# A change to a kernel

A Trainium2 kernel in raw Bass. Each change is traced through the code before it is run; then its result is given, and at the end why.

## The inputs

From the reference program:

~~~python
D_MODEL = 1024
BATCH = 1
SEQ = 512
DEPTH = 2
N_A_LAYERS = DEPTH // 2
N_B_LAYERS = DEPTH - N_A_LAYERS
A_HEADS = 8
A_HEAD_DIM = D_MODEL // A_HEADS
MOBA_BLOCK = 256
MOBA_TOPK = 3
MOBA_Q_CHUNK = 64
B_HEADS = 8
QK_NOPE_DIM = 128
QK_ROPE_DIM = 64
V_HEAD_DIM = D_MODEL // B_HEADS
Q_LORA_RANK = D_MODEL // 2
KV_LORA_RANK = D_MODEL // 4
MLA_Q_BLOCK = 128
D_FF = ((8 * D_MODEL // 3 + 255) // 256) * 256
ROPE_THETA = 10000.0
NORM_EPS = 1e-6
N_SUBLAYER_NORMS = 6
kernel_name = "yoco_moba_mla_macaron_sandwich"
_drawn_inputs = setup_inputs
def setup_inputs(seed: int = 0) -> dict:
    key = jax.random.key(seed)
    ks = jax.random.split(key, 20)
    def w(k, shape, fan_in):
        return jax.random.normal(k, shape, jnp.float32) * fan_in ** -0.5
    def gain(k, shape):
        return 1.0 + 0.02 * jax.random.normal(k, shape, jnp.float32)
    return {
        'x': jax.random.normal(ks[0], (BATCH, SEQ, D_MODEL), jnp.float32),
        'norm_gains': gain(ks[1], (DEPTH, N_SUBLAYER_NORMS, D_MODEL)),
        'ffn_w1': w(ks[2], (DEPTH, 2, D_MODEL, D_FF), D_MODEL),
        'ffn_w3': w(ks[3], (DEPTH, 2, D_MODEL, D_FF), D_MODEL),
        'ffn_w2': w(ks[4], (DEPTH, 2, D_FF, D_MODEL), D_FF),
        'moba_w_qkv': w(ks[5], (N_A_LAYERS, D_MODEL, 3 * A_HEADS * A_HEAD_DIM), D_MODEL),
        'moba_w_o': w(ks[6], (N_A_LAYERS, A_HEADS * A_HEAD_DIM, D_MODEL), A_HEADS * A_HEAD_DIM),
        'mla_w_dq': w(ks[7], (N_B_LAYERS, D_MODEL, Q_LORA_RANK), D_MODEL),
        'mla_q_norm': gain(ks[8], (N_B_LAYERS, Q_LORA_RANK)),
        'mla_w_uq': w(ks[9], (N_B_LAYERS, Q_LORA_RANK, B_HEADS * (QK_NOPE_DIM + QK_ROPE_DIM)), Q_LORA_RANK),
        'mla_w_o': w(ks[10], (N_B_LAYERS, B_HEADS * V_HEAD_DIM, D_MODEL), B_HEADS * V_HEAD_DIM),
        'kv_in_norm': gain(ks[11], (D_MODEL,)),
        'w_dkv_kr': w(ks[12], (D_MODEL, KV_LORA_RANK + QK_ROPE_DIM), D_MODEL),
        'kv_norm': gain(ks[13], (KV_LORA_RANK,)),
        'w_ukv': w(ks[14], (KV_LORA_RANK, B_HEADS * (QK_NOPE_DIM + V_HEAD_DIM)), KV_LORA_RANK),
    }
def setup_inputs(seed=0):
    import zlib
    import numpy as np
    out = dict(_drawn_inputs(seed))
    spreads = {}
    factors = {'mla_q_norm': 8.0, 'kv_in_norm': 5.434, 'kv_norm': 5.03}
    for name, (base, spread) in spreads.items():
        noise = np.random.default_rng([zlib.crc32(name.encode()), seed]).standard_normal(out[name].shape)
        drawn = base * np.exp(spread * noise) if base else spread * noise
        out[name] = jnp.asarray(drawn.astype(out[name].dtype))
    for name, factor in factors.items():
        out[name] = (out[name] * factor).astype(out[name].dtype)
    return out
~~~

## The kernel

This version passes the check below. Parts that the changes do not touch are left out, as marked.

~~~python
from contextlib import ExitStack
import concourse.bass as bass
from concourse import mybir
ALU = mybir.AluOpType
ACT = mybir.ActivationFunctionType
F32 = mybir.dt.float32
F32R = mybir.dt.float32r
AX_X = mybir.AxisListType.X
P = 128
SLOTS = 4
UT = 8
NEG = -3.0e38
def yoco_kernel(nc: bass.Bass, x, norm_gains, ffn_w1, ffn_w3, ffn_w2, moba_w_qkv, moba_w_o, mla_w_dq,
                mla_q_norm, mla_w_uq, mla_w_o, kv_in_norm, w_dkv_kr, kv_norm, w_ukv,
                rope_a, rope_r, out):
    _, S, D = x.shape
    L, _, _, FF = ffn_w1.shape
    KD = D // P
    KF = FF // P
    TS = S // P
    HEADS = moba_w_o.shape[1] // P
    QR = mla_w_dq.shape[2]
    KQ = QR // P
    KVR = kv_norm.shape[0]
    KK = KVR // P
# ... lines 26 to 31 left out
    DOWN = [min(UT, KF - s) for s in range(0, KF, UT)]
    ND = len(DOWN)
    assert KD == UT and KF == 22 and ND == 3 and TS == 4 and HEADS == 8 and ROPE == 64 and KQ == 4 and KK == 2
    FS, KH = 6, KD // 2
    FAST = KF - FS
# ... lines 37 to 49 stand in the diff
    R0 = [sum(results[:i]) for i in range(len(stages))]
    assert all(u % SLOTS == 0 for u in U0)
    FFN_STAGE = {0: 0, 2: 1, 4: 2, 6: 3}
# ... lines 53 to 57 left out
    for st in FFN_STAGE:
# ... lines 59 to 65 left out
    (N_PRE0, N_F0, N_PRE1, N_MOBA, N_PRE2, N_F1, N_PRE3, N_CKV, N_F2, N_PRE4, N_CQ, N_MLA, N_PRE5, N_F3) = range(14)
    POST_FFN, POST_WO = (N_F0, N_F1, N_F2, N_F3), (N_MOBA, N_MLA)
    TAIL = [TAIL_FFN if n in POST_FFN else TAIL_WO if n in POST_WO else () for n in range(14)]
    LAST = [len(tail) for tail in TAIL]
# ... lines 70 to 76 left out
    EV0 = [sum(2 if i in POST_FFN + POST_WO else 1 for i in range(n)) for n in range(15)]
# ... lines 78 to 92 left out
    def gain(layer, s, k):
        return (layer * 6 + s) * KD + k
# ... lines 95 to 98 left out
    with ExitStack() as ctx:
# ... lines 100 to 115 left out
        raw = sb("raw", [P, SLOTS, UT, P])
        wh = sb("wh", [P, SLOTS, UT, P], F32R)
        wl = sb("wl", [P, SLOTS, UT, P], F32R)
# ... lines 119 to 123 left out
        Rb = sb("Rb", [P, S])
        sumsq = sb("sumsq", [P, S])
        usum = at("usum", [P, 4, HALF], F32, rb_at)
        T = [sb(f"tmp{i}", [P, S]) for i in range(4)]
# ... lines 128 to 130 left out
        ident = sb("ident", [P, P])
# ... lines 132 to 171 left out
        ckT = over("ckT", [P, 2, KK, S], F32R)
# ... lines 173 to 181 left out
        oM = (at("oM_hi", [P, HEADS, S], F32R, xg_base), at("oM_lo", [P, HEADS, S], F32R, oT_at + 4 * HEADS * S))
# ... lines 183 to 190 left out
        acc = [ctx.enter_context(nc.psum_tensor(f"acc{i}", [P, S], F32)) for i in range(4)]
# ... lines 192 to 197 left out
        def square_buf(n, i):
            if n == N_CQ:
                return (cosR, sinR, prob[:, 0:S])[i - 1]
            return T[0] if n in POST_FFN else T[(i - 1) % 3]
        def vT_bank(n):
            return acc[3] if n else aux
        def tail_banks(n, e):
            if n in POST_FFN:
                return ((acc[2], acc[3]), (sco[1], sco[2]))[e]
            return ((acc[2], acc[3], acc[0], acc[1]), (sco[1], sco[2], acc[2], acc[3]))[e]
# ... lines 208 to 214 stand in the diff
        wo_bank = (acc[0], acc[1], sco[1], sco[2])
        def sem(name):
            return ctx.enter_context(nc.semaphore(name))
        raw_full = [sem(f"raw_full{i}") for i in range(SLOTS)]
# ... lines 219 to 226 left out
        w_lo = sem("w_lo")
        unit_done = sem("unit_done")
        head_psum = sem("head_psum")
        half_psum = sem("half_psum")
        evacuated = sem("evacuated")
# ... lines 232 to 245 left out
        var_psum = sem("var_psum")
# ... lines 247 to 249 left out
        r_ready = sem("r_ready")
# ... lines 251 to 268 left out
        table_ready = sem("table_ready")
        swapped = sem("swapped")
        roped = sem("roped")
# ... lines 272 to 277 stand in the diff
        softmax_step = sem("softmax_step")
        nmx_ready = sem("nmx_ready")
        exp_ready = sem("exp_ready")
# ... lines 281 to 288 left out
        cq_lo = sem("cq_lo")
# ... lines 290 to 294 left out
        def f32(ap):
            return ap.bitcast(F32)
# ... lines 297 to 306 left out
        def tile_banks(j):
            return acc[j], duo[j][:].rearrange("p (a s) -> p a s", s=HALF)
        def x_quarters():
            return ((slice(0, KH), half(0)), (slice(KH, KH + 2), half(0)), (slice(KH + 2, KD), half(0)),
                    (slice(KH, KD), half(1)))
        def out_part(i):
# ... lines 313 to 338 stand in the diff
                if isinstance(u, int) and u < SLOTS:
                    return
                sp.wait_ge(w_lo, u - SLOTS + 1)
            def load(slot, j, src):
                n, w = src.shape[1], src.shape[2]
                sp.dma_start(raw[:, slot, j:j + n, 0:w], src).then_inc(raw_full[slot], 16)
# ... lines 345 to 348 left out
            def ffn(st, layer, i):
# ... lines 350 to 355 left out
                if st == 0:
                    load_x(0)
                    for a, w in enumerate((w1, w3)):
                        sp.dma_start(raw[:, a, 0:KH], w[:, 0:KH, 0:P]).then_inc(first_in[a], 16)
# ... lines 360 to 373 left out
                def read(w):
                    sp.wait_ge(w_lo, w + 2)
# ... lines 376 to 391 left out
            def shared_kv():
                dkv = kpn(w_dkv_kr)
                plain(KV_U0, dkv, range(0, KVR, P))
                for part in range(2):
                    u = KV_U0 + KK + part
                    slot_free(u)
                    sp.dma_start(raw[:, u % SLOTS, 0:UT // 2, 0:ROPE],
                                 dkv[:, part * UT // 2:(part + 1) * UT // 2, KVR:KVR + ROPE]
                                 ).then_inc(raw_full[u % SLOTS], 16)
            def load_x(e):
                for c in range(HT * e, HT * (e + 1)):
                    sp.dma_start(xin[:, c], x[0, c * P:(c + 1) * P]).then_inc(x_in[c], 16)
            ffn(0, 0, 0)
            qkv = kpn(moba_w_qkv[0])
            plain(U0[1], qkv, [HEADS * P * a + P * h for h in range(HEADS) for a in range(3)])
            plain(U0[1] + 3 * HEADS, kpn(moba_w_o[0]), range(0, D, P))
            ffn(2, 0, 1)
# ... lines 409 to 415 stand in the diff
                    sp.dma_start(raw[:, u % SLOTS, 0:KQ, c:c + ROPE], uq[:, :, src:src + ROPE]
                                 ).then_inc(raw_full[u % SLOTS], 16)
                u += 1
                for h in (2 * g, 2 * g + 1):
# ... lines 420 to 426 stand in the diff
            ov = out[0].rearrange("(e c p) d -> p e c d", p=P, c=HT)
            for q in range(KD // 2):
                sp.wait_ge(copied_act, q + 1)
                sp.dma_start(ov[:, 0, :, 2 * P * q:2 * P * (q + 1)], xout[:, 0, :, 2 * P * q:2 * P * (q + 1)]
                             ).then_inc(stored, 16)
            for i in range(4):
                sp.wait_ge(copied_dve, i + 1)
                c, cols = out_part(i)
                sp.dma_start(ov[:, 1, c, cols], xout[:, 1, c, cols]).then_inc(stored, 16)
            sp.wait_ge(stored, 16 * KD)
        @block.gpsimd
        def _(pool):
            g = nc.gpsimd
            g.memset(ident[:], 0.0).then_inc(const_ready, 1)
# ... lines 441 to 444 left out
            def rsqrt(ev, cols=slice(0, TS)):
                pool.wait_ge(var_ready, ev + 1)
                g.tensor_tensor(rtok[:, cols], var[:, cols], neghalf[:, cols], ALU.pow).then_inc(rtok_ready, 1)
# ... lines 448 to 472 left out
            pool.wait_ge(cq_lo, KK + 3)
# ... lines 474 to 482 left out
        def _(act):
            s = nc.scalar
            COPY, SQUARE, EXP, SILU = ACT.Copy, ACT.Square, ACT.Exp, ACT.Silu
# ... lines 486 to 492 left out
            def split(u):
                if u < NU:
                    split_hi(u % SLOTS, units[u][0], u, landed[u])
# ... lines 496 to 531 left out
            def x_update(t, n, g_post, u, gcol, n_pre):
                last = LAST[n] - 1
# ... lines 534 to 557 left out
            def ffn(st, n_post, g_pre, g_post, kv=None):
# ... lines 559 to 609 left out
                def x_part(i):
                    ks, cols = x_quarters()[i]
# ... lines 612 to 710 left out
            def v_split(n):
                act.wait_ge(vT_psum, n + 1)
                s.activation(values_of(n)[0], vT_bank(n)[:].rearrange("p (t d) -> p t d", d=P), COPY
                             ).then_inc(v_hi, 1)
            def out_proj(u, n, g_post):
                for m in range(TAIL_WO[0]):
                    if m:
                        split(u + m + SLOTS)
                    else:
                        v = u + SLOTS
                        act.wait_ge(raw_full[v % SLOTS], landed[v])
                        act.wait_ge(unit_done, u + 1)
                        for k, signal in ((0, wo_hi), (KH, w_hi)):
                            s.activation(wh[:, v % SLOTS, k:k + KH], raw[:, v % SLOTS, k:k + KH], COPY
                                         ).then_inc(signal, 1)
                    act.wait_ge(unit_done, u + m + 1)
                    square(n, m, wo_bank[m][:])
                    y_tile(m, wo_bank[m], g_post)
# ... lines 729 to 828 left out
            for w in (KV_U0 + KK, KV_U0 + KK + 1):
                act.wait_ge(raw_full[w % SLOTS], landed[w])
                act.wait_ge(unit_done, w - SLOTS + 1)
                s.activation(wh[:, w % SLOTS, 0:UT // 2, 0:ROPE], raw[:, w % SLOTS, 0:UT // 2, 0:ROPE], COPY
                             ).then_inc(w_hi, 1)
            def kv_results():
                split(KV_U0 + 4)
                split(KV_U0 + 5)
                for i in range(KK):
                    act.wait_ge(evacuated, R0[KV_ST] + SLOTS + i + 1)
                    square(N_CKV, i, ck[:, i])
                act.wait_ge(evacuated, R0[KV_ST] + SLOTS + KK + 1)
                for i, o in ((ROPE, 0), (0, ROPE)):
                    s.activation(T[2][o:o + ROPE], T[1][i:i + ROPE], COPY).then_inc(kr_swapped, 1)
# ... lines 843 to 848 left out
            u, r = U0[5], R0[5]
            x_update(X_F2, N_F2, gain(1, 1, 0), u, gain(1, 2, 0), N_PRE4)
            for i in range(KK):
                s.activation(ckT[:, 0, i], ck[:, i], COPY).then_inc(cq_hi, 1)
            s.activation(key_hi, ck[:, KK], COPY).then_inc(cq_hi, 1)
            def cq_hi_of(m):
                act.wait_ge(unit_done, u + m + 1)
# ... lines 856 to 869 stand in the diff
            def rotated(gg, i):
                act.wait_ge(roped, 2 * HEADS + 2 + gg)
                part(qrT[ROPE * i:ROPE * (i + 1), i], T[3][ROPE * i:ROPE * (i + 1)])
            def direct(a, h, dst):
                act.wait_ge(*head_result(a, h))
                part(dst, att_banks[5][mla_rr[a, h]][:])
            direct("k", 0, kh[:, 0])
            probT_zeros()
# ... lines 878 to 888 stand in the diff
                turn = nxt and h % 2
                if h:
                    probT_split(n - 1, (0,))
                if turn:
# ... lines 893 to 902 left out
                if nxt:
                    direct("k", h + 1, kh[:, 0])
                if turn:
                    rotated((h + 1) // 2, 0)
                    rotated((h + 1) // 2, 1)
# ... lines 908 to 924 stand in the diff
            ffn(6, N_F3, gain(1, 4, 0), gain(1, 5, 0))
            act.wait_ge(sumsq_added, A0[N_F3] + SQUARES[N_F3] - 1)
            for e in range(2):
# ... lines 928 to 936 left out
            for i in range(4):
                act.wait_ge(x_psum, KD + KD // 2 + i + 1)
                c, cols = out_part(i)
                s.activation(xout[:, 1, c, cols], xt_bank[i][:], COPY).then_inc(copied_act, 1)
        @block.vector
        def _(dve):
            v = nc.vector
            def split_lo(slot, tiles, u):
                dve.wait_ge(w_hi, u + 1)
                v.tensor_tensor(wl[:, slot, 0:tiles], raw[:, slot, 0:tiles], f32(wh[:, slot, 0:tiles]),
                                ALU.subtract).then_inc(w_lo, 1)
            def split(u):
                if u < NU:
                    split_lo(u % SLOTS, units[u][0], u)
            def split_first(u, half_done):
# ... lines 952 to 956 left out
                v.tensor_tensor(wl[:, u, k], raw[:, u, k], f32(wh[:, u, k]), ALU.subtract
                                ).then_inc(w_lo if half_done else first_lo, 1)
# ... lines 959 to 967 left out
            def norm_var(n, e=0, cols=slice(0, TS)):
                dve.wait_ge(var_psum, EV0[n] + e + 1)
                row_sums(var[:, cols], e).then_inc(var_ready, 1)
            def row_sums(dst, e):
                return v.tensor_reduce(dst, norm_bank[e].rearrange("p (c k) -> p c k", c=dst.shape[1]), AX_X, ALU.add)
            def norm_factor(n):
                dve.wait_ge(r_psum, SPREAD0[n] + 1)
                v.tensor_copy(Rb[:], aux[:]).then_inc(r_ready, 1)
                dve.wait_ge(r_ready, EV0[n] + 1)
            def gated_split(t, nth, m, gcol, dst, cols):
                dve.wait_ge(xhi_ready, XG0[t] + nth + 1)
                v.scalar_tensor_tensor(out=dst[:, 1, m, cols], in0=xT[:, m, cols],
                                       scalar=gains[:, gcol + m:gcol + m + 1], in1=f32(dst[:, 0, m, cols]),
                                       op0=ALU.mult, op1=ALU.subtract).then_inc(xg_ready, 1)
            def post_var(n, e):
                norm_var(n, e, slice(HT * e, HT * (e + 1)))
            def x_group(t, n, e, group, groups, r_end):
# ... lines 985 to 994 left out
                last = group == len(groups) - 1
# ... lines 996 to 1052 left out
            def ffn(st, n_post, kv=None):
# ... lines 1054 to 1079 left out
                if kv is not None:
                    before, after = kv
# ... lines 1082 to 1132 left out
                def tile_lo(w, i, slot):
                    dve.wait_ge(w_hi, w + i + 1)
                    if i == 2:
                        cols = slice(2 * UT, 3 * UT + KH)
# ... lines 1137 to 1150 left out
                def x_part(i):
                    ks, cols = x_quarters()[i]
# ... lines 1153 to 1269 left out
            def v_split(n):
                dve.wait_ge(v_hi, n + 1)
                v_h, v_l = values_of(n)
                v.tensor_tensor(v_l, vT_bank(n)[:].rearrange("p (t d) -> p t d", d=P), f32(v_h),
                                ALU.subtract).then_inc(v_lo, 1)
            def out_proj(u, n):
                for m in range(TAIL_WO[0]):
                    if m:
                        split(u + m + SLOTS)
                        add_square(n, m)
                    else:
                        w, nth = u + SLOTS, POST_WO.index(n)
                        for k, high, count, signal in ((0, wo_hi, nth + 1, wo_lo), (KH, w_hi, w + 1, w_lo)):
                            dve.wait_ge(high, count)
                            v.tensor_tensor(wl[:, w % SLOTS, k:k + KH], raw[:, w % SLOTS, k:k + KH],
                                            f32(wh[:, w % SLOTS, k:k + KH]), ALU.subtract).then_inc(signal, 1)
# ... lines 1286 to 1388 left out
            for w in (KV_U0 + KK, KV_U0 + KK + 1):
                dve.wait_ge(w_hi, w + 1)
                v.tensor_tensor(wh[:, w % SLOTS, 0:UT // 2, ROPE:2 * ROPE], raw[:, w % SLOTS, 0:UT // 2, 0:ROPE],
                                f32(wh[:, w % SLOTS, 0:UT // 2, 0:ROPE]), ALU.subtract).then_inc(w_lo, 1)
            def kv_results():
                split(KV_U0 + 4)
                split(KV_U0 + 5)
                for m in range(KK):
                    dve.wait_ge(unit_done, KV_U0 + m + 1)
                    v.tensor_tensor(ck[:, m], sco[1 + m][:], Rb[:], ALU.mult).then_inc(evacuated, 1)
                dve.wait_ge(unit_done, KV_U0 + KK + 2)
                dve.wait_ge(hid_ready, KF * FFN_STAGE[KV_ST] + 2)
                v.tensor_tensor(T[1][:], sco[0][:], Rb[:], ALU.mult).then_inc(evacuated, 1)
# ... lines 1402 to 1405 left out
                v.tensor_tensor(T[3][:], T[1][:], T[2][:], ALU.add).then_inc(kr_summed, 1)
# ... lines 1407 to 1409 left out
                v.tensor_tensor(T[0][:], T[3][:], cosT[:], ALU.mult).then_inc(table_ready, 1)
# ... lines 1411 to 1413 left out
            def ck_scale():
                dve.wait_ge(r_psum, SPREAD0[N_CKV] + 1)
                for i in range(KK):
                    v.scalar_tensor_tensor(out=ck[:, i], in0=ck[:, i], scalar=gains[:, G_KV + i:G_KV + i + 1],
                                           in1=aux[:], op0=ALU.mult, op1=ALU.mult
                                           ).then_inc(r_ready if i == KK - 1 else table_ready, 1)
# ... lines 1420 to 1423 left out
            for i in range(KK):
                dve.wait_ge(cq_hi, i + 1)
                v.tensor_tensor(ckT[:, 1, i], ck[:, i], f32(ckT[:, 0, i]), ALU.subtract).then_inc(cq_lo, 1)
            dve.wait_ge(cq_hi, KK + 1)
            v.tensor_tensor(key_rest, ck[:, KK], f32(key_hi), ALU.subtract).then_inc(cq_lo, 1)
            dve.wait_ge(cq_lo, KK + 1)
            for i in range(2):
                v.tensor_scalar(key_lo[i], f32(key_rest), row_half[:, i:i + 1], None, ALU.mult).then_inc(cq_lo, 1)
            def cq_lo_of(m):
                dve.wait_ge(cq_hi, KK + 1 + m + 1)
                dve.wait_ge(sq_ready, SQ0[N_CQ] + m + 1)
# ... lines 1435 to 1457 stand in the diff
                rows, beside = slice(ROPE * i, ROPE * (i + 1)), slice(ROPE * (1 - i), ROPE * (2 - i))
                dve.wait_ge(part_hi, parts[0] + 1)
                v.tensor_tensor(qrT[beside, i], T[3][rows], f32(qrT[rows, i]), ALU.subtract).then_inc(part_lo, 1)
                parts[0] += 1
# ... lines 1462 to 1476 stand in the diff
                step(row_sums(var[:], 0))
                v.scalar_tensor_tensor(out=var[:], in0=xvar[:], scalar=EPS * QR / KVR, in1=var[:],
                                       op0=ALU.mult, op1=ALU.add).then_inc(var_ready, 1)
            def query_scale():
                dve.wait_ge(rtok_ready, RT0[N_CQ] + 1)
                v.tensor_scalar(qscale[:], rtok[:], B_SCALE * (QR / KVR) ** 0.5, None, ALU.mult).then_inc(r_ready, 1)
                dve.wait_ge(r_ready, EV0[N_CQ] + 1)
            for h in range(HEADS):
                nxt = h + 1 < HEADS
                n = HEADS + h
                turn = nxt and h % 2
# ... lines 1488 to 1498 left out
                if nxt and not early:
# ... lines 1500 to 1502 left out
                if nxt and not turn:
                    softmax_max(n, None if h else query_scale, lambda: direct("k", h + 1, kh))
                else:
# ... lines 1506 to 1520 stand in the diff
                if h and not turn:
# ... lines 1522 to 1532 stand in the diff
            ffn(6, N_F3)
            r_end = R0[6] + results[6]
# ... lines 1535 to 1539 left out
            dve.wait_ge(var_psum, EV0[N_F3] + 2)
            row_sums(var[:, HT:TS], 1).then_inc(var_ready, 1)
            dve.wait_ge(rtok_ready, RT0[N_F3] + 2)
            for i in range(4):
                dve.wait_ge(yt_psum, i + 1)
                dve.wait_ge(copied_act, KD // 2 + i + 1)
                c, cols = out_part(i)
                v.scalar_tensor_tensor(out=xout[:, 1, c, cols], in0=yt_bank[i][:], scalar=rtok[:, HT + c:HT + c + 1],
                                       in1=xout[:, 1, c, cols], op0=ALU.mult, op1=ALU.add).then_inc(copied_dve, 1)
        @block.tensor
        def _(pe):
# ... lines 1551 to 1565 left out
            def mean(n, e=0, cols=range(TS), parts=None):
# ... lines 1567 to 1569 left out
                if EV0[n]:
                    pe.wait_ge(r_ready, EV0[n])
# ... lines 1572 to 1589 left out
            def unit(u, dst, moving, n=UT, **kw):
                pe.wait_ge(w_lo, u + 1)
                tiles(dst, u % SLOTS, 0, n, moving, **kw).then_inc(unit_done, 1)
# ... lines 1593 to 1606 left out
            def quad(st, xg0, n_post, n_pre, between=None):
                u, r = U0[st], R0[st]
                def among(p, e):
                    def after(k):
                        first = e == 0
# ... lines 1612 to 1647 left out
            def ffn(st, xg0, n_last, n_pre, n_post, between=None):
# ... lines 1649 to 1709 left out
                def down(m, s, dst, cols=slice(0, S), before=None):
                    w = d0 + ND * m + s
                    pe.wait_ge(w_lo, w + 1)
                    return tiles(dst[:, cols], w % SLOTS, 0, DOWN[s], hidden(s, cols), start=s == 0,
                                 stop=s == ND - 1, before=before)
                for m in range(TAIL_FFN[0]):
                    if m < 4:
                        pe.wait_ge(hid_ready, KF * nth + KF - (m == 0))
                    else:
                        pe.wait_ge(evacuated, r0 + m - 3)
                    for s in range(ND):
                        def late(k, s=s):
                            if UT * s + k in hid0:
                                pe.wait_ge(hid_lo, hid0[UT * s + k])
                        down(m, s, acc[m % 4], before=late if m == 0 else None).then_inc(unit_done, 1)
                a, b = TAIL_FFN
                banks = [tail_banks(n_post, e) for e in range(2)]
                pe.wait_ge(evacuated, r0 + a - 3)
                for s in range(ND - 1):
                    down(a, s, banks[0][0], half(0))
                    down(a, s, banks[1][0], half(1)).then_inc(unit_done, 1)
                down(a, ND - 1, banks[0][0], half(0)).then_inc(half_psum, 1)
                pe.wait_ge(evacuated, r0 + b - 3)
# ... lines 1733 to 1735 left out
                down(a, ND - 1, banks[1][0], half(1),
                     before=lambda k: post_mean(n_post, 0) if k == 3 else None).then_inc(unit_done, 1)
                for s in range(ND):
# ... lines 1739 to 1743 left out
                    down(b, s, banks[1][1], half(1), before=first_norm).then_inc(unit_done, 1)
            def att_dst(st, rr):
                if att_free[st][rr]:
                    pe.wait_ge(evacuated, R0[st] + att_free[st][rr])
                return att_banks[st][rr][:]
            def scores(n, rope=None):
                if n:
                    pe.wait_ge(exp_ready, TS * n)
                for c in range(TS):
                    if n == 0 and c == TS - 1:
                        pe.wait_ge(evacuated, R0[1] + 5)
# ... lines 1755 to 1757 left out
                    ins = product(dst, qh[:, 0, c * P:(c + 1) * P], qh[:, 1, c * P:(c + 1) * P],
                                  kh[:, 0, 0:w], kh[:, 1, 0:w], True, rope is None)
                    if rope is not None:
                        q_rows = qrT[:, rope, c * P:(c + 1) * P]
                        t.matmul(dst, q_rows, key_hi[:, 0:w], start=False, stop=False)
                        ins = t.matmul(dst, q_rows, key_lo[rope][:, 0:w], start=False, stop=True)
                    if c:
                        ins.then_inc(score_psum, 1)
# ... lines 1766 to 1772 stand in the diff
                    o = 0
                    for j in PIECES[b]:
                        for c in range(j, TS):
                            ins = t.transpose(piece_bank[b][:, o:o + P], prob_of(n, c, j), ident[:])
                            o += P
                    ins.then_inc(probT_psum, 1)
            def values(n):
                if n:
# ... lines 1781 to 1787 stand in the diff
                        pe.wait_ge(probT_lo, 3 * n + j + 1)
                    w = max(TS - j, 2) * P
                    end = TOFF[j] + (TS - j) * P
                    ins = product(aux[:, S - w:S], v_h[:, j], v_l[:, j], probT[:, 0, end - w:end],
                                  probT[:, 1, end - w:end], j == 0, j == TS - 1)
                ins.then_inc(pv_psum, 1)
            def value_transposes(n, r_count):
# ... lines 1795 to 1801 stand in the diff
                last = heads + HEADS - 1
                def heads_out(cols=slice(0, S)):
                    return lambda k: (o_of(heads + k, 0)[:, cols], o_of(heads + k, 1)[:, cols])
                def heads_done(m, first, end):
                    if first == 0:
                        pe.wait_ge(w_lo, u + m + 1)
                    return tiles(wo_bank[m][:], (u + m) % SLOTS, 0, end, heads_out(), start=first == 0,
                                 stop=end == HEADS, k0=first)
# ... lines 1810 to 1816 stand in the diff
                pe.wait_ge(o_lo, last - 1)
                heads_done(0, HEADS - 3, HEADS - 2)
                prob_transposes(last - 1, (2,))
                pe.wait_ge(evacuated, att)
                heads_done(1, 0, HEADS - 2)
                values(last - 1)
                pe.wait_ge(exp_ready, TS * (last + 1))
# ... lines 1824 to 1830 left out
                pe.wait_ge(o_lo, last + 1)
                for m in range(4):
                    heads_done(m, HEADS - 1, HEADS).then_inc(unit_done, 1)
                for i, m in enumerate(TAIL_WO):
                    if i > 1:
                        pe.wait_ge(evacuated, att + i - 1)
                    if i:
                        pe.wait_ge(w_lo, u + m + 1)
                    else:
                        pe.wait_ge(wo_lo, POST_WO.index(n) + 1)
                    def rest_of_unit(k, i=i, m=m):
                        if (i, k) == (0, KH):
                            pe.wait_ge(w_lo, u + m + 1)
                    tiles(tail_banks(n, 0)[i][:, half(0)], (u + m) % SLOTS, 0, UT, heads_out(half(0)),
                          before=rest_of_unit).then_inc(half_psum, 1)
                for i, m in enumerate(TAIL_WO):
# ... lines 1847 to 1851 left out
                    pe.wait_ge(evacuated, att + i + 3)
                    unit(u + m, tail_banks(n, 1)[i][:, half(1)], heads_out(half(1)), before=first_norm)
            pe.wait_ge(const_ready, 3)
            def x_transposes(e):
                for c in range(HT * e, HT * (e + 1)):
                    pe.wait_ge(x_in[c], 16)
                for q in range(KD // 2):
# ... lines 1859 to 1865 left out
                    if e == 0 and q == 0:
                        pe.wait_ge(gains_in, 64)
                        t.transpose(acc[3][:, 0:NG], gin[0:NG, :], ident[0:NG, 0:NG]).then_inc(gains_psum, 1)
# ... lines 1869 to 1880 left out
            for h in range(HEADS - 1):
# ... lines 1882 to 1888 left out
                if h + 2 < HEADS:
                    if h == 0:
                        pe.wait_ge(v_lo, 1)
                    qkv_unit(3 * h + 6)
                if h + 2 < HEADS:
                    value_transposes(h + 1, r + 3 * h + 6)
            out_proj(1, u + 3 * HEADS, 3 * HEADS, N_MOBA, 0, lambda: moba_scores(HEADS - 1))
            ffn(2, XG0[X_MOBA], N_MOBA, N_PRE2, N_F1)
            ffn(KV_ST, XG0[X_F1], N_F1, N_PRE3, N_F2)
# ... lines 1898 to 1915 stand in the diff
                pe.wait_ge(part_lo, 2 * HEADS + h + 1)
                scores(HEADS + h, h % 2)
            for h in range(HEADS - 1):
# ... lines 1919 to 1921 left out
                mla_scores(h)
                if h == 0:
# ... lines 1924 to 1941 stand in the diff
                for k in range(KH):
                    ins = t.transpose(bank[:, k * P:(k + 1) * P],
                                      src[:, KH * d + k, (HT + c) * P:(HT + c + 1) * P], ident[:])
                return ins
            for i in range(4):
                pe.wait_ge(copied_act, i + 1)
                rows_part(xt_bank[i], xT, i).then_inc(x_psum, 1)
                if i == 0:
                    post_mean(N_F3, 1)
                    pe.wait_ge(evacuated, R0[6] + results[6])
# ... lines 1952 to 1982 left out
~~~

## The check

Each version is built for the chip and then run in the instruction-level simulator with its race detector on. The run must end, and the outputs must be finite and agree with the reference within bounds. A version can fail by a data race, a semaphore race, a deadlock, NaN or inf, wrong values, a read of memory that it has not written, or a refusal by the build. The simulator fills memory that was never written with NaN and refuses most reads of bytes that still belong to an earlier tile.

## Change 1, to the kernel above

~~~diff
--- before.py
+++ after.py
@@ -37,13 +37,15 @@
     FFN_U = [(UT, 1)] * (2 * FS) + [(UT, 1), (UT, 1), (UT + KH, 0), (0, 0)] * FAST + [(n, 1) for n in DOWN] * KD
     MOBA_U = [(UT, 1)] * (3 * HEADS + KD)
     KV_U = [(UT, 1)] * KK + [(UT // 2, 1)] * 2
-    MLA_U = [(UT, 1)] * KQ + [(KQ, 2), (UT, 3), (UT, 3)] * (HEADS // 2) + [(UT, 1)] * KD
+    MLA_U = [(UT, 1)] * KQ + [(KH, 1)] * 4 + [(KQ, 2), (KQ + KK, 2), (KQ + KK, 2)] * (HEADS // 2) + [(UT, 1)] * KD
     stages = [FFN_U, MOBA_U, FFN_U, [], FFN_U[:SLOTS] + KV_U + FFN_U[SLOTS:], MLA_U, FFN_U]
     KV_ST = 4
     KV_U0 = sum(len(s) for s in stages[:KV_ST]) + SLOTS
     TAIL_FFN, TAIL_WO = (KD - 2, KD - 1), (KD - 4, KD - 3, KD - 2, KD - 1)
+    VM = KQ + 2 * TS
+    MLA_R = VM + 5 * (HEADS // 2)
     FFN_R, WO_R = 2 * FS + KD + len(TAIL_FFN), KD + len(TAIL_WO)
-    results = [FFN_R, 3 * HEADS + WO_R, FFN_R, 0, FFN_R + KK + 1, KQ + 7 * (HEADS // 2) + WO_R, FFN_R]
+    results = [FFN_R, 3 * HEADS + WO_R, FFN_R, 0, FFN_R + KK + 1, MLA_R + WO_R, FFN_R]
     units = [u for s in stages for u in s]
     NU = len(units)
     U0 = [sum(len(s) for s in stages[:i]) for i in range(len(stages))]
@@ -208,7 +210,7 @@
         def last_square(n, i):
             return (T[1], T[2], T[0], Rb)[i]
         att_banks, att_free = {}, {}
-        for st, special in ((1, {4: sco[2], 5: acc[0], 6: aux}), (5, {KQ: sco[1], KQ + 1: sco[2]})):
+        for st, special in ((1, {4: sco[2], 5: acc[0], 6: aux}), (5, {**dict(enumerate((*acc, *sco, aux, *acc))), VM: sco[1], VM + 1: sco[2]})):
             att_banks[st] = [special.get(rr, acc[rr if rr < 4 else rr % 2]) for rr in range(results[st] - WO_R)]
             att_free[st] = [max([i + 1 for i in range(rr) if att_banks[st][i] is b], default=0)
                             for rr, b in enumerate(att_banks[st])]
@@ -272,6 +274,7 @@
         part_hi = sem("part_hi")
         part_lo = sem("part_lo")
         vT_psum = sem("vT_psum")
+        latent_psum = sem("latent_psum")
         v_hi = sem("v_hi")
         v_lo = sem("v_lo")
         score_psum = sem("score_psum")
@@ -313,26 +316,30 @@
             c, d = divmod(i, 2)
             return c, slice(D // 2 * d, D // 2 * (d + 1))
         def values_of(n):
+            if n >= HEADS:
+                return tuple(oM[a][:, n - HEADS].rearrange("p (t d) -> p t d", d=P) for a in range(2))
             return vh[:, n % 2, 0], vh[:, n % 2, 1]
+        def latent_part(i, a):
+            g, c = divmod(i, TS)
+            return oM[a][:, KH * g:KH * (g + 1), c * P:(c + 1) * P]
         def o_of(n, a):
             return oT[:, a, n] if n < HEADS else oM[a][:, n - HEADS]
         def q_of(_):
             return lambda k: (cqT[:, 0, k], cqT[:, 1, k])
-        mla_rr = {("k", 0): KQ, ("r", 0): KQ + 1, ("v", 0): KQ + 2, ("q", 0): KQ + 3}
+        mla_rr = {("k", 0): VM, ("r", 0): VM + 1, ("q", 0): VM + 2}
         for h in range(1, HEADS):
-            for a in ("r",) * (h % 2 == 0) + ("q", "k", "v"):
-                mla_rr[a, h // 2 if a == "r" else h] = KQ + len(mla_rr)
+            for a in ("r",) * (h % 2 == 0) + ("q", "k"):
+                mla_rr[a, h // 2 if a == "r" else h] = VM + len(mla_rr)
         def mla_unit(gg, h=None):
-            return U0[5] + KQ + 3 * gg + (0 if h is None else 1 + h % 2)
+            return U0[5] + KQ + 4 + 3 * gg + (0 if h is None else 1 + h % 2)
         def mla_splits(h):
             if h % 2 == 0:
                 return [mla_unit((h + 2) // 2) + 2]
             return [mla_unit((h + 3) // 2) + i for i in range(2 if h + 1 < HEADS else 1)]
         def head_result(a, h):
             if h == 0:
-                return {"k": (head_psum, 1), "v": (head_psum, 2), "q": (unit_done, mla_unit(0, 0) + 1)}[a]
-            return {"q": (head_psum, 2 * h + 1), "k": (head_psum, 2 * h + 2),
-                    "v": (unit_done, mla_unit(h // 2, h) + 1)}[a]
+                return {"k": (head_psum, 1), "q": (unit_done, mla_unit(0, 0) + 1)}[a]
+            return {"q": (head_psum, h + 1), "k": (unit_done, mla_unit(h // 2, h) + 1)}[a]
         @block.sync
         def _(sp):
             def slot_free(u):
@@ -409,7 +416,13 @@
             ffn(4, 1, 0)
             plain(U0[5], kpn(mla_w_dq[0]), range(0, QR, P))
             uq, ukv = kpn(mla_w_uq[0]), kpn(w_ukv)
-            u = U0[5] + KQ
+            per_head = w_ukv.rearrange("(k p) (h a d) -> p k h a d", p=P, h=HEADS, a=2)
+            for i in range(4):
+                u = U0[5] + KQ + i
+                slot_free(u)
+                sp.dma_start(raw[:, u % SLOTS, 0:KH], per_head[:, i % KK, KH * (i // KK):KH * (i // KK + 1), 1]
+                             ).then_inc(raw_full[u % SLOTS], 16)
+            u = U0[5] + KQ + 4
             for g in range(HEADS // 2):
                 slot_free(u)
                 for c, src in rope_columns(HQ * 2 * g + P, HQ * (2 * g + 1) + P):
@@ -420,7 +433,6 @@
                     slot_free(u)
                     load(u % SLOTS, 0, uq[:, :, HQ * h:HQ * h + P])
                     load(u % SLOTS, KQ, ukv[:, :, 2 * P * h:2 * P * h + P])
-                    load(u % SLOTS, KQ + KK, ukv[:, :, 2 * P * h + P:2 * P * (h + 1)])
                     u += 1
             plain(u, kpn(mla_w_o[0]), range(0, D, P))
             ffn(6, 1, 1)
@@ -856,14 +868,27 @@
                 s.activation(cqT[:, 0, m], acc[m][:], COPY, scale=gains[:, G_Q + m:G_Q + m + 1]
                              ).then_inc(cq_hi, 1)
                 square(N_CQ, m, acc[m][:])
+            def latent_hi(i):
+                g, c = divmod(i, TS)
+                act.wait_ge(*((latent_psum, (TS - 1) * g + c + 1) if c < TS - 1 else (unit_done, u + KQ + KK * (g + 1))))
+                s.activation(latent_part(i, 0), att_banks[5][KQ + i][:].rearrange("p (h d) -> p h d", d=P), COPY
+                             ).then_inc(v_hi, 1)
             split(u + 4)
             cq_hi_of(0)
             split(u + 5)
             cq_hi_of(1)
+            split(u + 6)
+            cq_hi_of(2)
+            split(u + 7)
+            cq_hi_of(3)
             load_table(EXP)
-            cq_hi_of(2)
-            cq_hi_of(3)
-            split(u + 6)
+            for i in range(TS):
+                latent_hi(i)
+            split(u + 8)
+            split(u + 9)
+            for i in range(TS, 2 * TS):
+                latent_hi(i)
+            split(u + 10)
             def exchanged(gg, i):
                 act.wait_ge(evacuated, r + mla_rr["r", gg] + 1)
                 exchange_head(ROPE * i)
@@ -878,11 +903,10 @@
             exchanged(0, 0)
             exchanged(0, 1)
             direct("q", 0, qh[:, 0])
-            v_split(HEADS)
             rotated(0, 0)
             rotated(0, 1)
-            split(u + 7)
-            split(u + 8)
+            split(u + 11)
+            split(u + 12)
             for h in range(HEADS):
                 nxt = h + 1 < HEADS
                 n = HEADS + h
@@ -908,17 +932,14 @@
                 softmax_exp(n)
                 if turn:
                     o_split(n - 1)
-                    v_split(n + 1)
                 else:
                     for w in mla_splits(h):
                         split(w)
                 if h and not turn:
                     o_split(n - 1)
-                if nxt and not turn:
-                    v_split(n + 1)
             probT_split(2 * HEADS - 1, (0, 1, 2))
             o_split(2 * HEADS - 1)
-            out_proj(u + KQ + 12, N_MLA, gain(1, 3, 0))
+            out_proj(u + KQ + 16, N_MLA, gain(1, 3, 0))
             x_update(X_MLA, N_MLA, gain(1, 3, 0), U0[6], gain(1, 4, 0), N_PRE5)
             split(U0[6] + 4)
             split(U0[6] + 5)
@@ -1435,23 +1456,33 @@
                 v.scalar_tensor_tensor(out=cqT[:, 1, m], in0=acc[m][:], scalar=gains[:, G_Q + m:G_Q + m + 1],
                                        in1=f32(cqT[:, 0, m]), op0=ALU.mult, op1=ALU.subtract
                                        ).then_inc(evacuated, 1)
+            def latent_lo(i):
+                dve.wait_ge(v_hi, HEADS + i + 1)
+                v.tensor_tensor(latent_part(i, 1), att_banks[5][KQ + i][:].rearrange("p (h d) -> p h d", d=P),
+                                f32(latent_part(i, 0)), ALU.subtract).then_inc(evacuated, 1)
             split(u + 4)
             cq_lo_of(0)
             dve.wait_ge(var_psum, EV0[N_PRE4] + 1)
             row_sums(xvar[:], 0).then_inc(r_ready, 1)
             split(u + 5)
-            for m in range(1, KQ):
-                cq_lo_of(m)
+            cq_lo_of(1)
             split(u + 6)
+            cq_lo_of(2)
+            split(u + 7)
+            cq_lo_of(3)
+            for i in range(TS):
+                latent_lo(i)
+            split(u + 8)
+            split(u + 9)
+            for i in range(TS, 2 * TS):
+                latent_lo(i)
+            split(u + 10)
             def direct(a, h, dst):
                 dve.wait_ge(*head_result(a, h))
                 dve.wait_ge(part_hi, parts[0] + 1)
                 v.tensor_tensor(dst[:, 1], att_banks[5][mla_rr[a, h]][:], f32(dst[:, 0]), ALU.subtract
                                 ).then_inc(evacuated, 1)
                 parts[0] += 1
-            def copy_v(h):
-                dve.wait_ge(*head_result("v", h))
-                v.tensor_copy(Rb[:], att_banks[5][mla_rr["v", h]][:]).then_inc(evacuated, 1)
             def products(gg):
                 rope_products(mla_unit(gg) + 1, att_banks[5][mla_rr["r", gg]][:], cosT, sinT)
             def rotated(i):
@@ -1462,15 +1493,13 @@
             parts = [2 * HEADS]
             direct("k", 0, kh)
             products(0)
-            copy_v(0)
             for m in range(1, KQ):
                 add_square(N_CQ, m)
             direct("q", 0, qh)
-            v_split(HEADS)
             rotated(0)
             rotated(1)
-            split(u + 7)
-            split(u + 8)
+            split(u + 11)
+            split(u + 12)
             def query_var():
                 dve.wait_ge(var_psum, EV0[N_CQ] + 1)
                 dve.wait_ge(r_ready, EV0[N_PRE4] + 1)
@@ -1506,15 +1535,12 @@
                     softmax_max(n)
                     if nxt:
                         direct("k", h + 1, kh)
-                if nxt:
-                    copy_v(h + 1)
                 if turn:
                     rotated(0)
                     rotated(1)
                 softmax_norm(n)
                 if turn:
                     o_split(n - 1)
-                    v_split(n + 1)
                 else:
                     for w in mla_splits(h):
                         split(w)
@@ -1522,11 +1548,9 @@
                     o_split(n - 1)
                 if h % 2 == 0 and h + 2 < HEADS:
                     products((h + 2) // 2)
-                if nxt and not turn:
-                    v_split(n + 1)
             probT_split(2 * HEADS - 1, (0, 1, 2))
             o_split(2 * HEADS - 1)
-            out_proj(u + KQ + 12, N_MLA)
+            out_proj(u + KQ + 16, N_MLA)
             x_update(X_MLA, N_MLA, gain(1, 4, 0), U0[6], R0[6])
             pre_norm(N_PRE5, U0[6])
             norm_factor(N_PRE5)
@@ -1766,7 +1790,7 @@
             def prob_transposes(n, pieces):
                 pe.wait_ge(prob_ready, TS * (n + 1))
                 for b in pieces:
-                    if b == 1 and (n + 1) % HEADS:
+                    if b == 1 and n + 1 < HEADS:
                         pe.wait_ge(v_lo, n + 2)
                     if b == 2:
                         pe.wait_ge(probT_lo, 3 * n + 1)
@@ -1781,7 +1805,10 @@
                     pe.wait_ge(o_lo, n)
                 else:
                     pe.wait_ge(evacuated, R0[1] + 7)
-                pe.wait_ge(v_lo, n + 1)
+                if n < HEADS:
+                    pe.wait_ge(v_lo, n + 1)
+                else:
+                    pe.wait_ge(evacuated, R0[5] + KQ + TS * ((n - HEADS) // KH + 1))
                 v_h, v_l = values_of(n)
                 for j in range(TS):
                     if j < 3:
@@ -1795,7 +1822,7 @@
                 pe.wait_ge(evacuated, r_count)
                 for j in range(TS):
                     ins = t.transpose(vT_bank(n)[:, j * P:(j + 1) * P],
-                                      (T[3] if n < HEADS else Rb)[:, j * P:(j + 1) * P], ident[:])
+                                      T[3][:, j * P:(j + 1) * P], ident[:])
                 ins.then_inc(vT_psum, 1)
             def out_proj(st, u, r, n, heads, last_scores):
                 att = R0[st] + r
@@ -1810,7 +1837,8 @@
                 pe.wait_ge(evacuated, att - 1)
                 pe.wait_ge(o_lo, last - 2)
                 heads_done(0, 0, HEADS - 3)
-                value_transposes(last, att)
+                if st == 1:
+                    value_transposes(last, att)
                 prob_transposes(last - 1, (0,))
                 last_scores()
                 prob_transposes(last - 1, (1,))
@@ -1898,18 +1926,30 @@
             u, r = U0[5], R0[5]
             quad(5, XG0[X_F2], N_F2, N_PRE4)
             def head_part(a, h, before=None):
-                first, n = {"q": (0, KQ), "k": (KQ, KK), "v": (KQ + KK, KK)}[a]
+                first, n = {"q": (0, KQ), "k": (KQ, KK)}[a]
                 w = mla_unit(h // 2, h)
                 pe.wait_ge(w_lo, w + 1)
                 return tiles(att_dst(5, mla_rr[a, h]), w % SLOTS, first, n, q_of(h) if a == "q" else from_x(ckT),
                              before=before)
+            pe.wait_ge(cq_lo, KK)
+            for i in range(4):
+                g, k = divmod(i, KK)
+                w = u + KQ + i
+                pe.wait_ge(w_lo, w + 1)
+                for c in range(TS):
+                    dst = att_banks[5][KQ + TS * g + c] if k else att_dst(5, KQ + TS * g + c)
+                    dst, cols = dst[:].rearrange("p (h d) -> p h d", d=P), slice(c * P, (c + 1) * P)
+                    w_h, w_l = wh[:, w % SLOTS, 0:KH], wl[:, w % SLOTS, 0:KH]
+                    t.matmul(dst, ckT[:, 0, k, cols], w_h, start=k == 0, stop=False)
+                    t.matmul(dst, ckT[:, 0, k, cols], w_l, start=False, stop=False)
+                    ins = t.matmul(dst, ckT[:, 1, k, cols], w_h, start=False, stop=k == KK - 1)
+                    if k == KK - 1 and c < TS - 1:
+                        ins.then_inc(latent_psum, 1)
+                ins.then_inc(unit_done, 1)
             pe.wait_ge(cq_lo, KK + 3)
             head_part("k", 0).then_inc(head_psum, 1)
-            unit(mla_unit(0), att_dst(5, mla_rr["r", 0]), q_of(0), KQ,
-                 before=lambda k: pe.wait_ge(evacuated, r + k + 1))
-            head_part("v", 0).then_inc(head_psum, 1)
+            unit(mla_unit(0), att_dst(5, mla_rr["r", 0]), q_of(0), KQ)
             head_part("q", 0).then_inc(unit_done, 1)
-            value_transposes(HEADS, r + mla_rr["v", 0] + 1)
             head_part("q", 1).then_inc(head_psum, 1)
             def mla_scores(h):
                 pe.wait_ge(evacuated, r + max(mla_rr["q", h], mla_rr["k", h]) + 1)
@@ -1924,18 +1964,18 @@
                     mean(N_CQ)
                 if h:
                     prob_transposes(n - 1, (1, 2))
-                head_part("k", h + 1).then_inc(head_psum, 1)
-                head_part("v", h + 1).then_inc(unit_done, 1)
-                if h:
+                head_part("k", h + 1).then_inc(unit_done, 1)
+                if h + 2 < HEADS and h % 2 == 0:
+                    gg = (h + 2) // 2
+                    unit(mla_unit(gg), att_dst(5, mla_rr["r", gg]), q_of(gg), KQ)
+                    if h:
+                        values(n - 1)
+                    head_part("q", h + 2).then_inc(head_psum, 1)
+                else:
+                    if h + 2 < HEADS:
+                        head_part("q", h + 2).then_inc(head_psum, 1)
                     values(n - 1)
-                if h + 2 < HEADS:
-                    if h % 2 == 0:
-                        gg = (h + 2) // 2
-                        unit(mla_unit(gg), att_dst(5, mla_rr["r", gg]), q_of(gg), KQ)
-                    head_part("q", h + 2).then_inc(head_psum, 1)
-                if h + 2 < HEADS:
-                    value_transposes(n + 1, r + mla_rr["v", h + 1] + 1)
-            out_proj(5, u + KQ + 12, KQ + 28, N_MLA, HEADS, lambda: mla_scores(HEADS - 1))
+            out_proj(5, u + KQ + 16, MLA_R, N_MLA, HEADS, lambda: mla_scores(HEADS - 1))
             ffn(6, XG0[X_MLA], N_MLA, N_PRE5, N_F3)
             def rows_part(bank, src, i):
                 c, d = divmod(i, 2)
~~~

### Trace

1. Hunks in order.
 - Unit table: stage 5 gains four `(KH, 1)` units, and the head units become `(KQ + KK, 2)`. `VM = 12`, `MLA_R = 32`.
 - `att_banks[5]`: entries 0–11 are `(*acc, *sco, aux, *acc)`; 12 and 13 are `sco[1]` and `sco[2]`.
 - New semaphore `latent_psum`. `values_of` for n ≥ HEADS and `latent_part` view `oM`. `mla_rr`, `mla_unit` and `head_result` are renumbered.
 - SP: four value-weight loads; the per-head v load goes.
 - ACT and DVE: `latent_hi`, `latent_lo`, moved splits; `copy_v` and the MLA `v_split` calls go.
 - PE: waits in `prob_transposes` and `values`, no MLA value transposes, latent matmuls, reordered head loop, `out_proj` indices.

2. Unit arithmetic. `MLA_U` has 4 + 4 + 12 + 8 = 28 units, a multiple of SLOTS, so `U0[6]` passes the assert. `mla_unit(0)` is u+8 and `out_proj` starts at u+20 = u+KQ+16. A latent unit has one load, matching its 1. A head unit now has two loads, matching its 2.

3. Evacuation numbering. `cq_lo_of` makes r+1..r+4 and `latent_lo` makes r+5..r+12, so k0 is r+13 = r+`mla_rr["k",0]`+1. After k, r, q of head 0 there are 14 q/k entries and 3 r entries, 20 in all, giving 32 = `MLA_R`. The dictionary order k0, r0, q0, q1, k1, r1, q2, k2 agrees with the PE order: before the loop k0, r0, q0, q1; trip 0 issues k1, r1, q2; trip 1 issues k2, q3. `head_psum` reads k0=1, q1=2, q2=3, which is h+1.

4. Could the latent phase deadlock? PE unit u+4 waits `w_lo` u+5. ACT `split(u+4)` waits for u's completion, and DVE's follows. ACT's `split(u+7)` waits for u+3, all before latent work. `latent_hi(0..2)` wait `latent_psum` 1..3, and `latent_hi(3)` waits `unit_done` u+6, the end of i=1. `split(u+8)` needs u+4 done, by then true. For i=2, `att_dst` waits r+1..r+4 for acc, produced by DVE before `latent_lo`. Units u+6 and u+7 were split before that. The second group ends at `latent_psum` 6 and `unit_done` u+8. No cycle appears.

5. `v_hi` count: MoBA gives 8, so `latent_lo(i)` waiting HEADS+i+1 is the matching count. ACT writes the halves in the same i order. `values(HEADS+h)` waits r+4+4·(h//4+1), that is r+8 or r+12, which covers every tile of its four heads.

6. Does `o_split` overwrite values still being read? The old v layout is now `oM[a][:, h]`, also the output of head h. `pv_psum` rises on the last matmul of that same head, and the Trainium skill's tensor engine page says matmuls complete in program order. The overwrite comes after those matmuls, provided `o_split` keys on that semaphore (its body is left out). `oM_hi` starts at `xg_base`; quad's reads of it precede the latent matmuls in PE order, and ACT writes only after one of those completes. What else overlays these bytes is left out.

7. Operands: dst `[P, 4, 128]` is one 2 KiB bank; moving `wh[:, slot, 0:KH]` is 512 columns; stationary is a 128-column slice of `ckT`. These are legal shapes. `start=k == 0` occurs only on the first matmul per bank, and the four banks of a group are distinct, so the interleaving of k over banks clears nothing.

8. Which accesses to the four new banks precede the first latent writes? For i=0, k=0, so `dst = att_dst(5, KQ + c)`, giving `sco[0]`, `sco[1]`, `sco[2]`, `aux` for c=0..3. All are first uses in `att_banks[5]`, so `att_free` is 0 and `att_dst` waits for nothing. The only waits are `pe.wait_ge(cq_lo, KK)` and `w_lo` ≥ u+5.

9. DVE order: the `cq_lo` producers for `ckT`, then `split(u + 4)` (raises `w_lo` to u+5), then `cq_lo_of(0)`, then `dve.wait_ge(var_psum, EV0[N_PRE4] + 1)` and `row_sums(xvar[:], 0)`, which reads `norm_bank[0]` in PSUM. PE's release therefore happens two DVE steps before that read. The read signals `r_ready`, on which the latent block does not wait.

10. Where is `norm_bank[0]`? Its line is left out, but the printed banks bound it. `acc` (4), `sco` (3, since 4+3+1+4 must reach `VM` = 12) and `aux` fill all eight banks, each `[P, S]` fp32 being 2 KiB. While xvar is read, `acc[0]`..`acc[3]` hold or receive the four cq units, read by `cq_lo_of(0..3)`. So the statistics must lie in one of `sco[0..2]` or `aux`. `mean(N_CQ)` coming after `mla_scores(0)` points to `aux`. The latent writes cover all 512 columns of all four, so the exact choice does not matter.

11. Does anything close this? Before the change `r0` waited `evacuated` through `before=lambda k: ... r + k + 1`; with k = 1, r+2 came from `cq_lo_of(1)`, after the xvar read on DVE. `k0` in `sco[1]` waited `cq_lo` KK+3 only, and `aux` was not written until `values`. The new block precedes those waits and writes `aux` with none. The i=2 waits on r+1..r+4 come after i=0 has already written. A hidden wait inside quad for this read would have to follow the completion of unit u, since `cq_lo_of(0)` needs it; nothing printed suggests one.

12. The consequence: PE writes a bank that DVE may still be reading, or may not yet have read. The Trainium skill's PSUM page counts a TensorE write beside a VectorE read of one bank and quadrant as a collision, not arbitrated by the chip. If PE wins, xvar is also wrong.

13. Remaining places: `Rb` loses its v copies, and `prob_transposes` loses a v wait whose purpose was the vanished `acc[3]` transpose. Neither adds an access.

14. Ranking: counts, shapes and the wait graph close. The unordered reuse of the statistics bank by the first latent writes does not, and it is met early in stage 5. The forecast is a data race on PSUM; the remaining doubt is the hidden placement of `norm_bank` and the body of `quad`.

Verdict before the run: it fails with a data race (chance of passing: 17 in 100).

### Result

The version failed with a data race.

~~~text
PsumBankConflict: PSUM bank conflict (core 0): PE WRITE(duo0) and the earlier DVE READ(duo0) both use PSUM bank 4, partitions 0-31, and nothing orders them: the earlier instruction is DVE instruction #1210 and engine PE is only synchronized with DVE instructions through #1208.
Prior Instruction I-5340 : DVE TensorReduce wait:S[var_psum]>=14 out=[dt.float32@rsums_75_set:[[4, 128], [1, 4]]] in=[dt.float32@duo0_set:[[1024, 128], [128, 4], [1, 128]]] op=AluOpType.add axis=AxisListType.X  update:S[r_ready]++1
Current Instruction I-12833 :  PE Matmult out=[dt.float32@duo0_set:[[1024, 128], [1, 512]]] in=[dt.float32r@wh_53_set:[[4096, 128], [1, 512]], dt.float32r@ckT_93_set+384:[[2048, 128], [1, 128]]] start_tensor_calc=True stop_tensor_calc=False tile_size=(128, 128) tile_position=(0, 0) 
~~~

## Trying a fix

Steps 9 and 11 found it. DVE #1210 is `row_sums(xvar[:], 0)`, waiting `var_psum` 14; #1208 fits `split(u + 4)`. `ckT_93_set+384` is c=3, so `duo0` is `aux`. PE must wait `r_ready` 14, that read's own signal, before the block.

~~~diff
--- before.py
+++ after.py
@@ -1933,4 +1933,5 @@
                              before=before)
             pe.wait_ge(cq_lo, KK)
+            pe.wait_ge(r_ready, EV0[N_PRE4] + 1)
             for i in range(4):
                 g, k = divmod(i, KK)
~~~

`EV0[N_PRE4]` is 13, so the wait asks for the increment that the reported reduction makes. That reduction needs `quad`'s statistics and unit u, both earlier on PE, so no cycle forms; the next `r_ready` increment, in `query_scale`, comes after this wait. Later bank reuses follow `evacuated`. The remaining risk is a second fault in what the early writes to `oM` overlay, or in the left-out lines of the reordered head loop. Chance of passing: 75 in 100.

The patched version passed the check.

The run confirms the `r_ready` wait in the simulator; it was not run on a chip. The wait cures the fault but adds more order than needed: "before the block" also holds back the writes to `sco[0]`, `sco[1]` and `sco[2]`, and their possible overlap with `cq_lo_of(0)` and the read, where a wait before `c` = 3 is enough. That the statistics come earlier in `quad` rested on left-out lines.

## Why change 1 failed

The deciding rule comes from the message and the Trainium skill's PSUM page: TensorE and VectorE may not meet in one bank and quadrant. The chip does not arbitrate, so a run there could be harmed too, if the two accesses overlap or if PE's write comes first.

Before the change, `head_part("k", 0)`, PE's first product after `quad`, waited `w_lo` u+6, which `split(u + 5)` raised after the read.

The trace in hindsight. The forecast was right. Steps 8 and 9 decided it. Step 10's placement rested on the left-out `norm_bank` line; the message settles it as `aux`.

Step 11 is false twice. "waited `cq_lo` KK+3 only": `head_part` also waited `w_lo`, for the old `mla_unit(0, 0)` = u+5, and that protected the old kernel. "`aux` was not written until `values`": `mean(N_CQ)` in trip 0 likely writes that bank (its body is left out), while the first `values(n - 1)` comes in trip 1.

Step 12's wrong xvar is the same fault, closed in the patched version. Its pass also settles, for the simulator, step 6's doubt about `oM`.

To carry over. When new matmuls move to the front of a stage and take PSUM banks with no earlier entry in the reuse table, check each bank for a last read or write outside that table, and compare the wait PE holds with that access's place in the other engine's order.
